# A change to a kernel

A Trainium2 kernel in raw Bass. Each change is traced through the code before it is run; then its result is given, and at the end why.

## The inputs

From the reference program:

~~~python
D_MODEL = 1024
BATCH = 1
SEQ = 1024
DEPTH = 1
DEC_BATCH = 8
DEC_SEQ = 1
PAST_LEN = 4096
PAGE_SIZE = 128
D_CONV = 512
CONV_W = 3
N_HEADS = 8
Q_LORA = 384
KV_LORA = 256
NOPE_DIM = 64
ROPE_DIM = 32
V_DIM = 64
QK_DIM = NOPE_DIM + ROPE_DIM
ROPE_BASE = 10000.0
ATTN_SCALE = QK_DIM ** -0.5
Q_BLOCK = 128
N_GROUPS = 4
EXP_PER_GROUP = 8
N_EXPERTS = N_GROUPS * EXP_PER_GROUP
TOP_K = 2
D_EXPERT = 512
MOE_BLOCK = 128
DN_ALPHA = (2 * DEPTH) ** 0.25
DN_BETA = (8 * DEPTH) ** -0.25
LN_EPS = 1e-5
RMS_EPS = 1e-6
_IN_SPLITS = (D_CONV, 2 * D_CONV, 3 * D_CONV, 3 * D_CONV + Q_LORA,
              3 * D_CONV + Q_LORA + KV_LORA, 3 * D_CONV + Q_LORA + KV_LORA + ROPE_DIM,
              3 * D_CONV + Q_LORA + KV_LORA + ROPE_DIM + D_MODEL)
IN_COLS = 3 * D_CONV + Q_LORA + KV_LORA + ROPE_DIM + 2 * D_MODEL
kernel_name = 'hybrid_conv_mla_hmoe_step'
~~~

The reference program's inputs, by name, type and shape:

~~~text
x_prompt: float32 [1, 1024, 1024]
x_sample: float32 [8, 1, 1024]
cache_ckv: float32 [1, 320, 128, 256]
cache_krope: float32 [1, 320, 128, 32]
state_conv: float32 [1, 8, 2, 512]
page_table: int32 [8, 32]
w_in: float32 [1, 1024, 4256]
conv_w: float32 [1, 3, 512]
q_norm_g: float32 [1, 384]
w_uq: float32 [1, 384, 768]
kv_norm_g: float32 [1, 256]
w_uk: float32 [1, 256, 8, 64]
w_uv: float32 [1, 256, 8, 64]
w_br_conv: float32 [1, 512, 1024]
w_br_attn: float32 [1, 512, 1024]
w_o: float32 [1, 1024, 1024]
ln1_g: float32 [1, 1024]
ln1_b: float32 [1, 1024]
router_w_group: float32 [1, 1024, 4]
router_b_group: float32 [1, 4]
router_w_expert: float32 [1, 1024, 32]
router_b_expert: float32 [1, 32]
w_gate: float32 [1, 32, 1024, 512]
w_up: float32 [1, 32, 1024, 512]
w_down: float32 [1, 32, 512, 1024]
ln2_g: float32 [1, 1024]
ln2_b: float32 [1, 1024]
~~~

## The kernel

This version passes the check below. Parts that the changes do not touch are left out, as marked.

~~~python
from contextlib import ExitStack
import numpy as np
import concourse.bass as bass
from concourse import mybir
F32 = mybir.dt.float32
I32 = mybir.dt.int32
U32 = mybir.dt.uint32
ALU = mybir.AluOpType
ACT = mybir.ActivationFunctionType
AX_X = mybir.AxisListType.X
ds = bass.ds
P = 128
D = 1024
SEQ = 1024
NS = 8
T = SEQ + NS
NT = SEQ // P + 1
KD = D // P
# ... lines 19 to 22 left out
NOPE, ROPE, VD = 64, 32, 64
# ... lines 24 to 28 left out
NLD = NPG // RT
# ... lines 30 to 32 left out
NE = NG * EG
FE = 512
ALPHA = 2.0 ** 0.25
LN_EPS, RMS_EPS = 1e-5, 1e-6
NOVER = (2 * T - 1) // P
NBLK = NE + NOVER
# ... lines 39 to 46 left out
def rows_of(t):
    return P if t < NT - 1 else NS
class Chain:
    def __init__(self, eng, sem):
        self.eng, self.sem, self.base, self.n = eng, sem, 0, 0
    def link(self, ins):
        self.n += 1
        ins.then_inc(self.sem, 1)
        self.eng.wait_ge(self.sem, self.base + self.n)
    def enter(self, i, per):
        self.base0, self.per, self.n0 = self.base + self.n, per, 0
        self.base, self.n = self.base0 + i * per, 0
    def leave(self, turns):
        assert self.n == self.per, (self.n, self.per)
        self.base, self.n = self.base0 + turns * self.per, 0
def build(nc, a):
    ctx = ExitStack()
    with ctx:
        def sem(name):
            return ctx.enter_context(nc.semaphore(name))
        arena = ctx.enter_context(nc.sbuf_tensor("arena", [P, 53200], F32))
        psum = ctx.enter_context(nc.psum_tensor("psum", [P, 8, 512], F32))
        ctx.enter_context(nc.allow_non_contiguous_dma(reason="small vectors laid out over partitions"))
        def at(off, *shape):
            n = int(np.prod(shape))
            v = arena[:, off:off + n]
            if len(shape) == 2:
                v = v.rearrange("p (a b) -> p a b", b=shape[1])
            if len(shape) == 3:
                v = v.rearrange("p (a b c) -> p a b c", b=shape[1], c=shape[2])
            return v
        class Zone:
            def __init__(self, lo, hi):
                self.o, self.hi = lo, hi
            def __call__(self, *shape):
                v = at(self.o, *shape)
                self.o += int(np.prod(shape))
                assert self.o <= self.hi, (self.o, self.hi)
                return v
        Z0, Z1, Z2, Z3, Z4, END = 0, 9216, 17472, 25664, 50240, 53200
        HALF_W = Z3 + 3 * KD * FE
        xT = at(Z0, KD, T)
        h_sb = at(Z0, NT, D)
# ... lines 90 to 154 left out
        z = Zone(cq_off, free3)
        gate_in = z(4, T)
        mT = at(Z1, KD, T)
        wo_sb = at(Z2, KD, D)
        z = Zone(HALF_W, Z4)
        xr = z(3, D)
        ln_t = z(2, D)
# ... lines 162 to 175 stand in the diff
        xg = z(2, D)
        xgT = z(2, KD, P)
        sig = z(FE)
        act_t = z(FE)
# ... lines 180 to 189 stand in the diff
        tri = z(P)
        small = z.o
        mask = z(P)
# ... lines 193 to 223 left out
        rsm = z(2, 4)
        bst = z(2, 6)
        mv = z(2, 2)
# ... lines 227 to 233 stand in the diff
        x_ld = [sem(f"x_ld{i}") for i in range(3)]
        xt_done = sem("xt_done")
        xt_act, xt_dve = sem("xt_act"), sem("xt_dve")
        w_ld = [sem(f"w_ld{i}") for i in range(6)]
# ... lines 238 to 247 left out
        NAT_OUT = [32 * ((NT - q + 1) // 2) for q in range(2)]
        nat_out = [sem("nat_out0"), sem("nat_out1")]
# ... lines 250 to 256 left out
        q_done, k_done = sem("q_done"), sem("k_done")
# ... lines 258 to 268 left out
        kn_ld = [[sem(f"kn_ld{p}{g}") for g in range(NLD)] for p in range(2)]
# ... lines 270 to 280 left out
        gate_ld, GATE_BASE = w_ld, (16, 16, 48, 16)
        sg_act = sem("sg_act")
        y_done, yc_dve, ya_dve, m_dve = sem("y_done"), sem("yc_dve"), sem("ya_dve"), sem("m_dve")
        ln1_ld = sem("ln1_ld")
        wo_done, r_dve, var_dve, sd_act = sem("wo_done"), sem("r_dve"), sem("var_dve"), sem("sd_act")
        h_dve, h_out = sem("h_dve"), sem("h_out")
        ht_done, ht_act, lg_done, lg_dve = sem("ht_done"), sem("ht_act"), sem("lg_done"), sem("lg_dve")
        pool_rt, sel_dve, gx_act = sem("pool_rt"), sem("sel_dve"), sem("gx_act")
        pos_done, oh_dve, tb_done, blk_dve = sem("pos_done"), sem("oh_dve"), sem("tb_done"), sem("blk_dve")
        we_ld = [[sem(f"we_ld{p}{m}") for m in range(3)] for p in range(2)]
        xg_ld = [sem("xg_ld0"), sem("xg_ld1")]
# ... lines 292 to 307 stand in the diff
        FB = 2
        def fill_ps(rows=P, lo=0):
            return psum[lo:lo + rows, FB:FB + 3, 0:SP3]
# ... lines 311 to 315 left out
        PRE_FILLS, N_FILLS = 24, 12 * 3 * KD
# ... lines 317 to 335 left out
        def _(sp):
            def load_x(t):
# ... lines 338 to 341 left out
                sp.dma_start(x_in[0:r, t % 3, :], src).then_inc(x_ld[t % 3], 16)
            for t in range(2):
                load_x(t)
            def load_w(slot, col, n=P, at_=0):
                sp.dma_start(wring[:, slot, :, at_:at_ + n], w_in[:, :, col:col + n]).then_inc(w_ld[slot], 16)
# ... lines 347 to 359 left out
            def load_head(h):
                sp.dma_start(wuq[:, :, 0:QK], w_uq[:, :, ds(h * QK, QK)]).then_inc(wuq_ld, 16)
                sp.dma_start(wuq[:, :, QK:QK + 16], w_uq[:, :, ds(h * QK + NOPE + 16, 16)]).then_inc(wuq_ld, 16)
# ... lines 363 to 374 left out
            for t in range(NT):
# ... lines 376 to 381 left out
                sp.dma_start(o1, nat[0:r, t % 2, 0:CL]).then_inc(nat_out[t % 2], 16)
                sp.dma_start(o2, nat[0:r, t % 2, CL:CL + ROPE]).then_inc(nat_out[t % 2], 16)
            with sp.Fori(0, NH // 2 - 1) as i:
                for par in range(2):
                    h = 2 * i + par
                    sp.wait_ge(k_done, h + 1)
# ... lines 388 to 390 left out
            sp.wait_ge(k_done, NH - 1)
# ... lines 392 to 406 left out
            def load_branch(j, par):
                for g, w in enumerate((w_bc, w_ba)):
                    sp.dma_start(wring[:, 2 * par + g, 0:4, :], w[:, :, ds(j * P, P)]).then_inc(wgate_ld[2 * par + g], 16)
                    sp.dma_start(gate_in[:, 2 * par + g, :], gates[ds(j, 1), g, :, :].rearrange("a p n -> (a p) n")).then_inc(gate_ld[2 * par + g], 16)
# ... lines 411 to 425 left out
            sp.wait_ge(m_dve, KD)
            def load_residual(t):
                src = a["x_prompt"][0, t * P:(t + 1) * P, :] if t < NT - 1 else a["x_sample"][:, 0, :]
                sp.dma_start(xr[0:rows_of(t), t % 3, :], src).then_inc(x_ld[t % 3], 16)
# ... lines 430 to 432 left out
            sp.dma_start(ln1g, a["ln1_g"][0].partition_broadcast(P)).then_inc(ln1_ld, 16)
            sp.dma_start(ln1b, a["ln1_b"][0].partition_broadcast(P)).then_inc(ln1_ld, 16)
            sp.dma_start(w_r[:, :, 0:NG], rw("router_w_group")).then_inc(ln1_ld, 16)
            sp.dma_start(w_r[:, :, NG:NG + NE], rw("router_w_expert")).then_inc(ln1_ld, 16)
# ... lines 437 to 443 stand in the diff
                    if used:
                        sp.wait_ge((g_done, u_done, d_done)[m], e - 1)
                    sp.dma_start(we[par][m], w).then_inc(we_ld[par][m], 16)
            load_expert(0, 0, used=False)
            for t in range(NT):
                sp.wait_ge(h_dve, t + 1)
# ... lines 450 to 463 stand in the diff
                with sp.Fori(0, NOVER) as o:
                    on = sp.value_load(ov_on[0:1, ds(o, 1)].bitcast(I32), min_val=0, max_val=1)
                    with sp.If(on):
                        e = sp.value_load(ov_e[0:1, ds(o, 1)].bitcast(I32), min_val=0, max_val=NE - 1)
# ... lines 468 to 484 stand in the diff
        @block.gpsimd
        def _(pool):
            pool.memset(ident, 0.0).then_inc(pool_const, 1)
# ... lines 488 to 493 left out
            pool.affine_select(out=ident, in_=ident, compare_op=ALU.not_equal, fill=1.0, base=0,
                               pattern=[[-1, P]], channel_multiplier=1).then_inc(pool_const, 1)
            pool.affine_select(out=mask, in_=mask, compare_op=ALU.is_ge, fill=NEG, base=0,
                               pattern=[[-1, P]], channel_multiplier=1).then_inc(pool_const, 1)
            pool.affine_select(out=tri, in_=tri, compare_op=ALU.is_gt, fill=0.0, base=0,
                               pattern=[[1, P]], channel_multiplier=-1).then_inc(pool_const, 1)
# ... lines 500 to 508 left out
            pool.dma_start(pt_i.bitcast(I32), a["page_table"].rearrange("b (g q) -> q (b g)", q=RT)).then_inc(idx_i, 16)
            pool.memset(sel, 1.0).then_inc(pool_sel, 1)
            pool.iota(row_i.bitcast(I32), pattern=[[0, 1]], base=0, channel_multiplier=1).then_inc(pool_sel, 1)
            pool.wait_ge(pool_sel, 1)
            RW = P // RT
            pool.affine_select(out=sel, in_=sel, compare_op=ALU.is_ge, fill=0.0, base=0, pattern=[[1, P]], channel_multiplier=-RW).then_inc(pool_sel, 1)
            pool.wait_ge(pool_sel, 3)
            pool.affine_select(out=sel, in_=sel, compare_op=ALU.is_ge, fill=0.0, base=RW - 1, pattern=[[-1, P]], channel_multiplier=RW).then_inc(pool_sel, 1)
# ... lines 517 to 519 left out
            kr_rows = a["cache_krope"][0].rearrange("n (s r) c -> (n s) (r c)", r=RT)
            def load_cache(b):
                for g in range(NLD):
# ... lines 523 to 531 stand in the diff
            load_cache(0)
            pool.wait_ge(ot_done, NQ)
            load_cache(1)
# ... lines 535 to 537 left out
            pool.wait_ge(small_left, OUT_LEFT)
            pool.wait_ge(ue_out, 32)
            pool.wait_ge(m_dve, KD)
# ... lines 541 to 581 stand in the diff
            pe.wait_ge(pool_const, NPC)
            for t in range(NT):
                r = rows_of(t)
                pe.wait_ge(x_ld[t % 3], 16 * (t // 3 + 1))
# ... lines 586 to 607 left out
            for n in range(NPRE):
# ... lines 609 to 612 left out
                else:
                    slot = n if n < SUM_KV else n - 1
                    pe.wait_ge(w_ld[slot], 48 if slot == 2 else 16)
# ... lines 616 to 621 left out
                if n == SUM_KV + 2:
                    pe.wait_ge(pool_sel, 4)
                    pe.wait_ge(idx_f, 1)
                    mm(psum[:, 7, 0:NS * NLD], sel, pt_f, start=True, stop=True).then_inc(idx_done, 1)
# ... lines 626 to 880 left out
            def router(t):
                r = rows_of(t)
                pe.wait_ge(h_dve, t + 1)
# ... lines 884 to 892 left out
                ins.then_inc(lg_done, 1)
            pe.wait_ge(m_dve, KD)
            pe.wait_ge(wuv_ld, 32)
            out_proj(0)
            pe.wait_ge(ln1_ld, 96)
# ... lines 898 to 903 left out
            mm(psum[:, 0, 0:NT * NE], tri, every(m12), start=True, stop=False)
            mm(psum[:, 0, 0:NT * NE], ones, every(cum[:, 0:NT, :]), start=False, stop=True)
            mm(psum[:, 1, 0:NE], ones, cum[:, NT, :], start=True, stop=True).then_inc(pos_done, 1)
            for n in range(2 * NT):
                r = rows_of(n % NT)
                pe.wait_ge(oh_dve, n // OH + 1)
                ins = mm(psum[:, 2, 0:NBLK], oh_row[0:r, n, :], oh_blk[0:r, n, :], start=(n == 0), stop=(n == 2 * NT - 1))
# ... lines 911 to 917 stand in the diff
                    ins = mm(psum[:, bank, :], xgT[:, xpar, k, :], w[:, k, :], start=(k == 0), stop=(k == KD - 1))
# ... lines 919 to 925 stand in the diff
                    for n in range(2):
                        ins = mm(psum[:, 5 + n, :], hhT[:, par, k, :], w[:, k, n * 512:(n + 1) * 512], start=(k == 0), stop=(k == 3))
                return ins
            def expert(e, half, par, first=False, last=False):
                pe.wait_ge(we_ld[par][0], 16 * half + 16)
# ... lines 931 to 934 left out
                pe.wait_ge(we_ld[par][1], 16 * half + 16)
                pe.wait_ge(hu_dve, e)
                up(3, we[par][1], par).then_inc(u_done, 1)
                if not last:
                    pe.wait_ge(xg_ld[1 - par], 16 * (half + par) + 16)
                    turn_block(1 - par).then_inc(te_done, 1)
                if not first:
                    pe.wait_ge(we_ld[1 - par][2], 16 * (half + par - 1) + 16)
                    pe.wait_ge(th_act, e)
                    pe.wait_ge(y_act, e - 1)
                    pe.wait_ge(y_dve, e - 1)
                    down(we[1 - par][2], 1 - par).then_inc(d_done, 1)
                pe.wait_ge(hu_dve, e + 1)
# ... lines 948 to 953 stand in the diff
            with pe.Fori(0, NE // 2 - 1) as i:
                expert(2 * i + 1, i, 1)
                expert(2 * i + 2, i + 1, 0)
            expert(NE - 1, NE // 2 - 1, 1, last=True)
            pe.wait_ge(we_ld[1][2], 16 * (NE // 2))
            pe.wait_ge(th_act, NE)
            pe.wait_ge(y_act, NE - 1)
            pe.wait_ge(y_dve, NE - 1)
            down(we[1][2], 1).then_inc(d_done, 1)
            pe.wait_ge(y_act, NE)
            pe.wait_ge(y_dve, NE)
            with pe.If(pe.value_load(ov_on[0:1, 0:1].bitcast(I32), min_val=0, max_val=1)):
                with pe.Fori(0, NOVER) as o:
                    on = pe.value_load(ov_on[0:1, ds(o, 1)].bitcast(I32), min_val=0, max_val=1)
                    with pe.If(on):
                        pe.wait_ge(ox_ld, 16 * o + 16)
                        pe.wait_ge(y_act, NE + o)
                        turn_block(0).then_inc(te_done, 1)
                        pe.wait_ge(te_act, NE + o + 1)
                        pe.wait_ge(ow_ld, 48 * o + 48)
# ... lines 974 to 976 left out
                        turn_hidden(0).then_inc(th_done, 1)
                        pe.wait_ge(th_act, NE + o + 1)
                        down(we[0][2], 0).then_inc(d_done, 1)
        @block.scalar
        def _(act):
# ... lines 982 to 986 left out
            for k, dsts in enumerate((((0, ckvT[:, 0, :]), (1, ckvT[:, 1, :])), ((4, cqT[:, 0, :]), (5, cqT[:, 1, :]), (6, cqT[:, 2, :])))):
                for n, dst in dsts:
                    act.wait_ge(proj_done, n + 1)
                    nc.scalar.copy(third(dst), bset(n % 2)).then_inc(setev[n % 2], 1)
                act.wait_ge(setev[1], (SUM_KV, SUM_Q)[k] // 2 + 1)
                nc.scalar.activation(rs[:, k, :], rs[:, k, :], ACT.Sqrt).then_inc(std_ready, 1)
            for t in range(NT):
                r = rows_of(t)
                if t < NQ:
                    act.wait_ge(v_done, t + 1)
                    nc.scalar.copy(v_sb[:, t, :, 0:VD], psum[:, t % 2, :].rearrange("p (h d) -> p h d", d=VD)).then_inc(v_act, 1)
                act.wait_ge(nat_done, t + 1)
                if t >= 2:
                    act.wait_ge(nat_out[t % 2], 32 * (t // 2))
                nc.scalar.copy(nat[0:r, t % 2, :], psum[0:r, 6 + t % 2, 0:CL + ROPE]).then_inc(nat_ev, 1)
            def take_qk(h, par):
                act.wait_ge(q_done, h + 1)
                nc.scalar.copy(third(qT[:, par, :]), fill_ps()).then_inc(fill_act, 1)
                act.wait_ge(k_done, h + 1)
                nc.scalar.copy(kT[0:NOPE, par, :], scores_ps[0:NOPE, :]).then_inc(k_act, 1)
# ... lines 1007 to 1038 left out
            def keys_left(b, g):
                act.wait_ge(kt_done, NKG * b + g + 1)
                nc.scalar.copy(kt_s[g // 2 % 2][:, 0, g % 2, :, :], psum[:, 0, :].rearrange("p (r n) -> p r n", n=P)).then_inc(kt_act, 1)
            def rope_turned(b, half):
                act.wait_ge(krt_done, 2 * b + half + 1)
                nc.scalar.copy(krt_s[:, half, :], psum[:, 5, :]).then_inc(krt_act, 1)
# ... lines 1045 to 1048 left out
            def probs_left(b):
                act.wait_ge(spt_done, b + 1)
                nc.scalar.copy(s_probT[:, 0:4, :, :].rearrange("p g q h -> p (g q h)"), psum[:, 6, :]).then_inc(spt_left, 1)
# ... lines 1052 to 1080 left out
            nc.scalar.activation(c_w[0:NS], c_dif[0:NS], ACT.Exp, scale=SCALE).then_inc(small_left, 1)
            act.wait_ge(ue_done, 1)
            nc.scalar.copy(uend_nat[0:10, :], psum[0:10, 1, :]).then_inc(ue_ev, 1)
            with act.Fori(0, KD // 2) as i:
                for par in range(2):
                    for g in range(2):
                        act.wait_ge(gate_ld[2 * par + g], GATE_BASE[2 * par + g] + 16 * i + 16)
                        nc.scalar.activation(gate_in[:, 2 * par + g, :], gate_in[:, 2 * par + g, :], ACT.Sigmoid).then_inc(sg_act, 1)
            for t in range(NT):
                r = rows_of(t)
                act.wait_ge(var_dve, t + 1)
                nc.scalar.activation(rsm[0:r, t % 2, 1:2], rsm[0:r, t % 2, 0:1], ACT.Sqrt).then_inc(sd_act, 1)
                act.wait_ge(ht_done, t + 1)
                if t >= 2:
                    act.wait_ge(lg_done, t - 1)
# ... lines 1096 to 1101 stand in the diff
                for n in banks:
                    ins = nc.scalar.copy(xgT[:, par, 4 * n:4 * n + 4, :].rearrange("p k n -> p (k n)"), psum[:, n, :])
                return ins
            def gate_sig():
# ... lines 1106 to 1123 stand in the diff
                if not last:
# ... lines 1125 to 1146 stand in the diff
                    with act.If(on):
                        act.wait_ge(te_done, NE + o + 1)
                        rows_turned(0, (0, 1)).then_inc(te_act, 1)
                        act.wait_ge(g_done, NE + o + 1)
                        gate_sig().then_inc(gs_act, 1)
                        act.wait_ge(th_done, NE + o + 1)
# ... lines 1153 to 1176 stand in the diff
        def _(dve):
            chain = Chain(dve, dve_chain)
            link = chain.link
            tt, stt = nc.vector.tensor_tensor, nc.vector.scalar_tensor_tensor
            for t in range(NT):
                r = rows_of(t)
# ... lines 1183 to 1195 left out
            for k, (xs, g, n, width, at_step) in enumerate(((ckvT, kvg, 2, CL, SUM_KV), (cqT, qg, 3, QL_, SUM_Q))):
                if k == 1:
# ... lines 1198 to 1204 left out
                    nc.vector.tensor_copy(pt_f, pt_i.bitcast(I32)).then_inc(idx_f, 1)
                    for c in range(3):
                        if c == 2:
                            dve.wait_ge(idx_done, 1)
                            nc.vector.tensor_scalar(cache_idx.bitcast(I32), psum[:, 7, 0:NS * NLD], float(P // RT), row_f, ALU.mult, ALU.add).then_inc(idx_ready, 1)
# ... lines 1210 to 1212 left out
                nc.vector.tensor_scalar(third(rs[:, k, :]), bset(1), 1.0 / width, RMS_EPS, ALU.mult, ALU.add).then_inc(setev[1], 1)
# ... lines 1214 to 1222 left out
            def rotate(h, par, pair):
# ... lines 1224 to 1227 left out
                tt(q[NOPE:QK, :], q[NOPE:QK, :], rope_tmp[NOPE:QK, :], ALU.add).then_inc(q_dve, 1)
# ... lines 1229 to 1396 left out
            ts = nc.vector.tensor_scalar
            def stats(v, r, s):
                link(nc.vector.bn_stats(bst[0:r, 0, :], v[:, 0:512]))
                link(nc.vector.bn_stats(bst[0:r, 1, :], v[:, 512:D]))
                link(nc.vector.bn_aggr(mv[0:r, s, :], bst[0:r]))
                return ts(rsm[0:r, s, 0:1], mv[0:r, s, 1:2], LN_EPS, None, ALU.add)
            def norm1(t):
# ... lines 1404 to 1414 left out
                tt(h_sb[0:r, t, :], v, ln1b[0:r], ALU.add).then_inc(h_dve, 1)
            def choose(t):
                r = rows_of(t)
                dve.wait_ge(lg_done, t + 1)
                lgt, let = psum[0:r, 6 + t % 2, 0:NG], psum[0:r, 6 + t % 2, NG:NG + NE]
                tt(lg[0:r, 0:NG], lgt, r_bias[0:r, 0:NG], ALU.add)
                tt(le[0:r], let, r_bias[0:r, NG:NG + NE], ALU.add).then_inc(lg_dve, 1)
# ... lines 1422 to 1435 left out
                tt(cum[:, t + 1, :], cum[:, t, :], m12[:, t, :], ALU.add).then_inc(sel_dve, 1)
                dve.wait_ge(sel_dve, t + 1)
            dve.wait_ge(ln1_ld, 96)
# ... lines 1439 to 1443 left out
            dve.wait_ge(pos_done, 1)
# ... lines 1445 to 1461 left out
            link(stt(out=r_d, in0=over_t(iota_f[:, 0:NE]), scalar=float(P), in1=r_pos, op0=ALU.mult, op1=ALU.add))
            link(tt(r_d, r_d, r_t, ALU.add))
            for k, m in enumerate((m1, m2)):
                link(tt(r_t, r_d, m, ALU.mult))
                link(nc.vector.tensor_reduce(d_f[:, k, :], r_t, AX_X, ALU.add))
            link(nc.vector.tensor_copy(slot_of.bitcast(I32), d_f))
            link(ts(row_i2.bitcast(I32), slot_of.bitcast(I32), P - 1, None, ALU.bitwise_and))
            link(ts(blk_i.bitcast(I32), slot_of.bitcast(I32), 7, None, ALU.logical_shift_right))
# ... lines 1470 to 1478 stand in the diff
                   wide(row_f2, P)[:, n:n + OH, :], ALU.is_equal).then_inc(oh_dve, 1)
            over_o = lambda v: v.rearrange("p (o e) -> p o e", o=1).broadcast_to([P, NOVER, NE])
            link(tt(o_cmp, over_o(total), iota_f[:, 0:NOVER].rearrange("p (o e) -> p o e", e=1).broadcast_to([P, NOVER, NE]), ALU.is_le))
# ... lines 1482 to 1497 stand in the diff
                dve.wait_ge(gm_dve, e + 1)
                dve.wait_ge(u_done, e + 1)
                tt(hid[:, par, :], act_t, psum[:, 3, :], ALU.mult).then_inc(hu_dve, 1)
# ... lines 1501 to 1524 stand in the diff
                    on = dve.value_load(ov_on[0:1, ds(o, 1)].bitcast(I32), min_val=0, max_val=1)
                    with dve.If(on):
                        dve.wait_ge(gs_act, NE + o + 1)
                        tt(act_t, sig, psum[:, 2, :], ALU.mult).then_inc(gm_dve, 1)
                        dve.wait_ge(gm_dve, NE + o + 1)
                        dve.wait_ge(u_done, NE + o + 1)
                        tt(hid[:, 0, :], act_t, psum[:, 3, :], ALU.mult).then_inc(hu_dve, 1)
# ... lines 1532 to 1546 stand in the diff
                link(nc.vector.reciprocal(rsm[0:r, s, 2:3], rsm[0:r, s, 1:2]))
# ... lines 1548 to 1554 stand in the diff
            for t in range(NT):
                if t + 1 < NT:
                    summed(t + 1)
# ... lines 1558 to 1561 left out
INS = ["x_prompt", "x_sample", "cache_ckv", "cache_krope", "state_conv", "page_table", "w_in", "conv_w", "q_norm_g",
# ... lines 1563 to 1567 left out
def rope_tables():
    pos = np.concatenate([np.arange(SEQ), np.full(NS, PAST)]).astype(np.float32)
    half = ROPE // 2
# ... lines 1571 to 1588 left out
~~~

## The check

Each version is built for the chip and then run in the instruction-level simulator with its race detector on. The run must end, and the outputs must be finite and agree with the reference within bounds. A version can fail by a data race, a semaphore race, a deadlock, NaN or inf, wrong values, a read of memory that it has not written, or a refusal by the build. The simulator fills memory that was never written with NaN and refuses most reads of bytes that still belong to an earlier tile. The race detector takes semaphore waits and drains, with what follows from them, as order. Queue order serves between TensorE's matmuls and transposes, except in the row-tile case below; on another engine it does not order a compute instruction's write after an earlier compute instruction's read, whatever the distance. It also counts as data races, when nothing orders them, two engines on one PSUM bank and 32-partition quadrant, reads included; two matmuls from different row tiles of one tiling mode into one bank and quadrant; and two Pool instructions in which different Q7 cores both read or both write the same 16 partitions, the cores being counted from each operand's start partition. A wait on an engine's compute instruction covers its earlier compute instructions. Most reads of SBUF or PSUM bytes last written under another tensor's name are refused, padding included.

## Change 1, to the kernel above

~~~diff
--- before.py
+++ after.py
@@ -162,14 +162,7 @@
         ln1g, ln1b = z(D), z(D)
         hT = z(2, KD, P)
         w_r = z(KD, NG + NE)
-        r_pos, r_d, r_t = z(NT, NE), z(NT, NE), z(NT, NE)
-        iota_i, iota_f = z(P), z(P)
-        oh_row = xr.rearrange("p a d -> p (a d)")[:, 0:2 * NT * P].rearrange("p (n c) -> p n c", c=P)
-        oh_blk = ln_t.rearrange("p a d -> p (a d)")[:, 0:2 * NT * NBLK].rearrange("p (n c) -> p n c", c=NBLK)
-        extra, skip, ob = z(NE), z(NE), z(2, NE)
-        o_cmp = z(NOVER, NE)
-        row_i2, blk_i = z(2, NT), z(2, NT)
-        row_f2, blk_f = z(2, NT), z(2, NT)
+        ah = z(2, D)
         z = Zone(Z3, Z4)
         we = [(z(KD, FE), z(KD, FE), z(4, D)) for _ in range(2)]
         z = Zone(Z1, Z3)
@@ -180,10 +173,16 @@
         hid = z(2, FE)
         hhT = z(2, 4, P)
         yo = z(2, D)
-        z = Zone(HALF_W, Z4)
-        y1, y2 = z(3, D), z(3, D)
-        fin = z(4, D)
-        ln2g, ln2b = z(D), z(D)
+        oh_at = z.o
+        oh_row = z(2 * NT, P)
+        oh_blk, oh_w = z(2 * NT, NBLK), z(2 * NT, NBLK)
+        r_pos, r_d, r_t = z(NT, NE), z(NT, NE), z(NT, NE)
+        extra, skip, ob = z(NE), z(NE), z(2, NE)
+        o_cmp = z(NOVER, NE)
+        row_i2, blk_i = z(2, NT), z(2, NT)
+        row_f2, blk_f = z(2, NT), z(2, NT)
+        fin = h_sb
+        ln2g, ln2b = at(oh_at, D), at(oh_at + D, D)
         z = Zone(Z4, END)
         ident = z(P)
         ones = z(P)
@@ -227,7 +226,9 @@
         wts, p_sum = z(2, NT), z(NT)
         d_f, slot_of = z(2, NT), z(2, NT)
         tok_i, tok_f = z(NT), z(NT)
-        blk_tok = z(NBLK)
+        iota_i, iota_f = z(P), z(P)
+        blk_tok, w_slot = z(NBLK), z(NBLK)
+        pad_row, blk_pad = z(1), z(NBLK)
         ov_f, ov_e, ov_on = z(NOVER), z(NOVER), z(NOVER)
         consts_in = sem("consts_in")
         pool_const = sem("pool_const")
@@ -292,16 +293,18 @@
         te_done, te_act, te_dve = sem("te_done"), sem("te_act"), sem("te_dve")
         g_done, u_done, gs_act, gm_dve, hu_dve = sem("g_done"), sem("u_done"), sem("gs_act"), sem("gm_dve"), sem("hu_dve")
         th_done, th_act, d_done, y_act, y_dve = sem("th_done"), sem("th_act"), sem("d_done"), sem("y_act"), sem("y_dve")
-        y_out = [sem("y_out0"), sem("y_out1")]
-        ow_ld, ox_ld, ov_out, fill_out = sem("ow_ld"), sem("ox_ld"), sem("ov_out"), sem("fill_out")
-        wt_rdy = sem("wt_rdy")
-        y1_act, sum_dve, nb_dve, n_act = sem("y1_act"), sem("sum_dve"), sem("nb_dve"), sem("n_act")
-        g_dve, f_pool = sem("g_dve"), sem("f_pool")
-        yg_ld, YG_BASE = xg_ld + kn_ld[0][0:1], [16 * (NE // 2)] * 2 + [32 * (NS // 2)]
-        f_out, F_BASE = nat_out + y_out, NAT_OUT + [16 * (NE // 2)] * 2
+        rows_out, sums_whole = sem("rows_out"), sem("sums_whole")
+        xg_clear = sem("xg_clear")
+        ow_ld, ox_ld, ov_out = sem("ow_ld"), sem("ox_ld"), sem("ov_out")
+        wt_rdy, ws_done, ws_dve = sem("wt_rdy"), sem("ws_done"), sem("ws_dve")
+        nb_dve, n_act = sem("nb_dve"), sem("n_act")
+        g_dve, f_pool, f_out = sem("g_dve"), sem("f_pool"), sem("f_out")
+        f_ld = x_ld + w_ld
+        F_BASE = [16 * 2 * (NT // 3)] * 3 + [b + 16 * (KD // 2) for b in GATE_BASE] + [16, 16]
+        ah_act, ah_out = sem("ah_act"), [sem("ah_out0"), sem("ah_out1")]
         gates = nc.dram_tensor("gates", (KD, 2, P, T), F32).ap()
         h_rows = nc.dram_tensor("h_rows", (T, D), F32).ap()
-        y_slots = nc.dram_tensor("y_slots", (NBLK * P, D), F32).ap()
+        sums = nc.dram_tensor("sums", (T + P, D), F32).ap()
         block = ctx.enter_context(nc.Block())
         NQ = SEQ // P
         scores_ps = psum[:, 0:2, :].rearrange("p b n -> p (b n)")
@@ -437,7 +440,7 @@
             sp.dma_start(r_bias[:, 0:NG], a["router_b_group"][0].partition_broadcast(P)).then_inc(ln1_ld, 16)
             sp.dma_start(r_bias[:, NG:NG + NE], a["router_b_expert"][0].partition_broadcast(P)).then_inc(ln1_ld, 16)
             def weights(e):
-                one = lambda n: a[n][0, ds(e, 1)].rearrange("o (k p) n -> p (o k) n", p=P)
+                one = lambda n: a[n][0, ds(e, 1)].rearrange("o (p k) n -> p (o k) n", p=P)
                 return one("w_gate"), one("w_up"), one("w_down")
             def load_expert(e, par, used=True):
                 for m, w in enumerate(weights(e)):
@@ -450,14 +453,15 @@
                 sp.dma_start(h_rows[t * P:t * P + rows_of(t), :], h_sb[0:rows_of(t), t, :]).then_inc(h_out, 16)
                 if t + 3 < NT:
                     load_residual(t + 3)
-            sp.wait_ge(blk_dve, 1)
+            sp.wait_ge(lg_done, NT)
+            sp.wait_ge(h_dve, NT)
             for q in range(2):
-                sp.wait_ge(xg_ld[q], 16)
+                sp.wait_ge(ah_out[q], 16 * ((NT - q + 1) // 2))
             load_expert(1, 1, used=False)
             with sp.Fori(0, NE // 2 - 1) as i:
                 for par in range(2):
                     load_expert(2 * i + 2 + par, par)
-            sp.wait_ge(d_done, NE)
+            sp.wait_ge(ws_dve, 1)
             sp.dma_start(ln2g, a["ln2_g"][0].partition_broadcast(P)).then_inc(ln1_ld, 16)
             sp.dma_start(ln2b, a["ln2_b"][0].partition_broadcast(P)).then_inc(ln1_ld, 16)
             with sp.If(sp.value_load(ov_on[0:1, 0:1].bitcast(I32), min_val=0, max_val=1)):
@@ -468,17 +472,21 @@
                         sp.wait_ge(d_done, NE + o)
                         for m, w in enumerate(weights(e)):
                             sp.dma_start(we[0][m], w).then_inc(ow_ld, 16)
+            sp.wait_ge(sums_whole, 1)
+            sp.wait_ge(h_out, 16 * NT)
+            for t in range(NT):
+                r = rows_of(t)
+                sp.dma_start(fin[0:r, t, :], sums[t * P:t * P + r, :]).then_inc(f_ld[t], 16)
             for t in range(NT):
                 sp.wait_ge(f_pool, t + 1)
                 dst = a["y_prompt"][0, t * P:(t + 1) * P, :] if t < NT - 1 else a["y_sample"][:, 0, :]
-                sp.dma_start(dst, fin[0:rows_of(t), t % 4, :]).then_inc(f_out[t % 4], 16)
+                sp.dma_start(dst, fin[0:rows_of(t), t, :]).then_inc(f_out, 16)
             sp.wait_ge(h_out, 16 * NT)
             sp.wait_ge(ue_out, 32)
             sp.wait_ge(pass_out, 16)
             for q in range(2):
                 sp.wait_ge(nat_out[q], NAT_OUT[q])
-            for q in range(4):
-                sp.wait_ge(f_out[q], F_BASE[q] + 16 * ((NT - q + 3) // 4))
+            sp.wait_ge(f_out, 16 * NT)
             for q in range(2):
                 sp.wait_ge(gate_out[q], 16 * NH)
         N_CONST, NPC = 8, 9
@@ -523,9 +531,6 @@
                     off = bass.IndirectOffsetOnAxis(ap=cache_idx[:, b * NLD + g:b * NLD + g + 1].bitcast(U32), axis=0)
                     pool.indirect_dma_start(kn[b % 2][:, g, :, :].rearrange("p r c -> p (r c)"), None, ckv_rows, off).then_inc(kn_ld[b % 2][g], 16)
                     pool.indirect_dma_start(kr_in[b % 2][:, g, :], None, kr_rows, off).then_inc(kn_ld[b % 2][g], 16)
-            for o in range(NOVER):
-                pool.wait_ge(k_done, o // 2 + 1)
-                pool.dma_start(y_slots[(NE + o) * P:(NE + o + 1) * P, :], a["x_prompt"][0, 0:P, :]).then_inc(fill_out, 16)
             pool.wait_ge(idx_ready, 1)
             pool.wait_ge(o_dve, NQ * NH)
             pool.wait_ge(gate_out[0], 16 * NH)
@@ -541,41 +546,48 @@
             for v, c in ((m1, 0.0), (m2, 0.0), (m12, 0.0), (cum[:, 0, :], 0.0), (gx, 0.0), (lg, -3e38)):
                 pool.memset(v, c).then_inc(pool_rt, 1)
             pool.iota(iota_i.bitcast(I32), pattern=[[1, P]], base=0, channel_multiplier=0).then_inc(pool_rt, 1)
-            pool.iota(tok_i.bitcast(I32), pattern=[[P, NT]], base=0, channel_multiplier=1).then_inc(pool_rt, 1)
+            pool.iota(tok_i.bitcast(I32), pattern=[[P, NT]], base=1, channel_multiplier=1).then_inc(pool_rt, 1)
             def gather_block(blk, par, loaded):
                 off = bass.IndirectOffsetOnAxis(ap=blk_tok[:, blk:blk + 1].bitcast(U32), axis=0)
-                pool.indirect_dma_start(xg[:, par, :], None, h_rows, off).then_inc(loaded, 16)
+                pool.indirect_dma_start(xg[:, par, :], None, h_rows, off, bounds_check=T - 1, oob_is_err=False).then_inc(loaded, 16)
+            def add_rows(blk, par, out):
+                off = bass.IndirectOffsetOnAxis(ap=blk_tok[:, blk:blk + 1].bitcast(U32), axis=0)
+                pool.indirect_dma_start(sums, off, yo[:, par, :], None, compute_op=ALU.add).then_inc(out, 16)
+            pool.wait_ge(pos_done, 1)
+            pool.memset(xg, 0.0).then_inc(xg_clear, 1)
+            pool.wait_ge(xg_clear, 1)
             pool.wait_ge(blk_dve, 1)
             pool.wait_ge(h_out, 16 * NT)
-            for e in range(NE):
-                if e >= 2:
-                    pool.wait_ge(te_done, e - 1)
-                gather_block(e, e % 2, xg_ld[e % 2])
+            for q in range(2):
+                pool.wait_ge(ah_out[q], 16 * ((NT - q + 1) // 2))
+            for e in range(NE + 4):
+                if e < NE:
+                    if e >= 2:
+                        pool.wait_ge(te_done, e - 1)
+                    gather_block(e, e % 2, xg_ld[e % 2])
+                if e >= 4:
+                    pool.wait_ge(y_act, e - 3)
+                    pool.wait_ge(y_dve, e - 3)
+                    if e >= 5:
+                        pool.wait_ge(rows_out, 16 * (e - 4))
+                    add_rows(e - 4, e % 2, rows_out)
             pool.wait_ge(te_done, NE)
+            pool.wait_ge(rows_out, 16 * NE)
             with pool.If(pool.value_load(ov_on[0:1, 0:1].bitcast(I32), min_val=0, max_val=1)):
                 for o in range(NOVER):
                     with pool.If(pool.value_load(ov_on[0:1, o:o + 1].bitcast(I32), min_val=0, max_val=1)):
                         if o > 0:
                             pool.wait_ge(te_done, NE + o)
                         gather_block(NE + o, 0, ox_ld)
+                        pool.wait_ge(y_act, NE + o + 1)
+                        add_rows(NE + o, 0, ov_out)
                         pool.wait_ge(ov_out, 16 * o + 16)
-                pool.wait_ge(blk_dve, 1)
-            pool.wait_ge(fill_out, 16 * NOVER)
-            for q in range(2):
-                pool.wait_ge(y_out[q], 16 * (NE // 2))
-            for t in range(NT + 3):
-                if t < NT:
-                    if t >= 3:
-                        pool.wait_ge(sum_dve, t - 2)
-                    r = rows_of(t)
-                    for k, y in enumerate((y1, y2)):
-                        off = bass.IndirectOffsetOnAxis(ap=slot_of[0:r, k, t:t + 1].bitcast(U32), axis=0)
-                        pool.indirect_dma_start(y[0:r, t % 3, :], None, y_slots, off).then_inc(yg_ld[t % 3], 16)
-                if t >= 3:
-                    r = rows_of(t - 3)
-                    v = fin[0:r, (t - 3) % 4, :]
-                    pool.wait_ge(g_dve, t - 2)
-                    pool.tensor_tensor(v, v, ln2b[0:r], ALU.add).then_inc(f_pool, 1)
+            pool.memset(pad_row, 0.0).then_inc(sums_whole, 1)
+            pool.wait_ge(ln1_ld, 96 + 32)
+            for t in range(NT):
+                v = fin[0:rows_of(t), t, :]
+                pool.wait_ge(g_dve, t + 1)
+                pool.tensor_tensor(v, v, ln2b[0:rows_of(t)], ALU.add).then_inc(f_pool, 1)
         @block.tensor
         def _(pe):
             mm = nc.tensor.matmul
@@ -911,7 +923,7 @@
             ins.then_inc(tb_done, 1)
             def turn_block(par):
                 for k in range(KD):
-                    ins = nc.tensor.transpose(psum[:, k // 4, (k % 4) * P:(k % 4 + 1) * P], xg[:, par, k * P:(k + 1) * P], ident)
+                    ins = nc.tensor.transpose(psum[:, k // 4, (k % 4) * P:(k % 4 + 1) * P], xg[:, par, k:D:KD], ident)
                 return ins
             def up(bank, w, xpar):
                 for k in range(KD):
@@ -919,7 +931,7 @@
                 return ins
             def turn_hidden(par):
                 for k in range(4):
-                    ins = nc.tensor.transpose(psum[:, 4, k * P:(k + 1) * P], hid[:, par, k * P:(k + 1) * P], ident)
+                    ins = nc.tensor.transpose(psum[:, 4, k * P:(k + 1) * P], hid[:, par, k:FE:4], ident)
                 return ins
             def down(w, par):
                 for k in range(4):
@@ -948,6 +960,11 @@
                 pe.wait_ge(th_act, e)
                 turn_hidden(par).then_inc(th_done, 1)
             pe.wait_ge(blk_dve, 1)
+            pe.wait_ge(wt_rdy, 1)
+            for n in range(2 * NT):
+                r = rows_of(n % NT)
+                ins = mm(psum[:, 7, 0:NBLK], oh_row[0:r, n, :], oh_w[0:r, n, :], start=(n == 0), stop=(n == 2 * NT - 1))
+            ins.then_inc(ws_done, 1)
             pe.wait_ge(xg_ld[0], 16)
             turn_block(0).then_inc(te_done, 1)
             expert(0, 0, 0, first=True)
@@ -1096,6 +1113,11 @@
                 for n in range(2):
                     ins = nc.scalar.copy(hT[:, t % 2, 4 * n:4 * n + 4, 0:r], psum[:, 4 + n, :].rearrange("p (k n) -> p k n", n=P)[:, :, 0:r])
                 ins.then_inc(ht_act, 1)
+                if t >= 2:
+                    act.wait_ge(ah_out[t % 2], 16 * (t // 2))
+                nc.scalar.mul(ah[0:r, t % 2, :], h_sb[0:r, t, :], ALPHA).then_inc(ah_act, 1)
+                act.wait_ge(ah_act, t + 1)
+                act.dma_start(sums[t * P:t * P + r, :], ah[0:r, t % 2, :]).then_inc(ah_out[t % 2], 16)
             act.wait_ge(sel_dve, NT)
             nc.scalar.activation(gx, gx, ACT.Exp).then_inc(gx_act, 1)
             def rows_turned(par, banks):
@@ -1106,18 +1128,14 @@
                 return nc.scalar.activation(sig, psum[:, 2, :], ACT.Sigmoid)
             def hidden_turned(par):
                 return nc.scalar.copy(hhT[:, par, :, :].rearrange("p k n -> p (k n)"), psum[:, 4, :])
-            def slots_out(blk, par, out):
-                act.dma_start(y_slots[ds(blk * P, P), :], yo[:, par, :]).then_inc(out, 16)
-            def down_out(e, half, par, reuse=True):
+            def weighted(blk, par, n):
+                return nc.scalar.activation(yo[:, par, n * 512:(n + 1) * 512], psum[:, 5 + n, :], ACT.Copy, scale=w_slot[:, ds(blk, 1)])
+            def down_out(e, par, reuse=True):
                 act.wait_ge(d_done, e + 1)
                 if reuse:
-                    act.wait_ge(y_out[par], 16 * half)
-                nc.scalar.copy(yo[:, par, 0:512], psum[:, 5, :]).then_inc(y_act, 1)
-            def store(e, par):
-                act.wait_ge(y_act, e + 1)
-                act.wait_ge(y_dve, e + 1)
-                slots_out(e, par, y_out[par])
-            def act_expert(e, half, par, first=False, last=False, reuse=True):
+                    act.wait_ge(rows_out, 16 * (e - 1))
+                weighted(e, par, 0).then_inc(y_act, 1)
+            def act_expert(e, par, first=False, last=False, reuse=True):
                 act.wait_ge(g_done, e + 1)
                 act.wait_ge(gm_dve, e)
                 gate_sig().then_inc(gs_act, 1)
@@ -1125,22 +1143,21 @@
                     act.wait_ge(te_done, e + 2)
                     rows_turned(1 - par, (0,)).then_inc(te_act, 1)
                 if not first:
-                    down_out(e - 1, half + par - 1, 1 - par, reuse)
+                    down_out(e - 1, 1 - par, reuse)
                 act.wait_ge(th_done, e + 1)
                 hidden_turned(par).then_inc(th_act, 1)
-                if not first:
-                    store(e - 1, 1 - par)
             act.wait_ge(te_done, 1)
             rows_turned(0, (0,)).then_inc(te_act, 1)
-            act_expert(0, 0, 0, first=True)
-            with act.Fori(0, NE // 2 - 1) as i:
-                act_expert(2 * i + 1, i, 1)
-                act_expert(2 * i + 2, i + 1, 0)
-            act_expert(NE - 1, NE // 2 - 1, 1, last=True)
-            down_out(NE - 1, NE // 2 - 1, 1)
-            store(NE - 1, 1)
-            for q in range(2):
-                act.wait_ge(y_out[q], 16 * (NE // 2))
+            act_expert(0, 0, first=True)
+            act.wait_ge(ws_dve, 1)
+            act_expert(1, 1, reuse=False)
+            act_expert(2, 0, reuse=False)
+            with act.Fori(1, NE // 2 - 1) as i:
+                act_expert(2 * i + 1, 1)
+                act_expert(2 * i + 2, 0)
+            act_expert(NE - 1, 1, last=True)
+            down_out(NE - 1, 1)
+            act.wait_ge(rows_out, 16 * NE)
             with act.If(act.value_load(ov_on[0:1, 0:1].bitcast(I32), min_val=0, max_val=1)):
                 with act.Fori(0, NOVER) as o:
                     on = act.value_load(ov_on[0:1, ds(o, 1)].bitcast(I32), min_val=0, max_val=1)
@@ -1153,24 +1170,13 @@
                         hidden_turned(0).then_inc(th_act, 1)
                         act.wait_ge(d_done, NE + o + 1)
                         act.wait_ge(ov_out, 16 * o)
-                        nc.scalar.copy(yo[:, 0, 0:512], psum[:, 5, :])
-                        nc.scalar.copy(yo[:, 0, 512:D], psum[:, 6, :]).then_inc(y_act, 1)
-                        act.wait_ge(y_act, NE + o + 1)
-                        slots_out(NE + o, 0, ov_out)
-            act.wait_ge(wt_rdy, 1)
-            def weighted(t):
-                r, s = rows_of(t), t % 3
-                act.wait_ge(yg_ld[t % 3], YG_BASE[t % 3] + 32 * (t // 3) + 32)
-                nc.scalar.activation(y1[0:r, s, :], y1[0:r, s, :], ACT.Copy, scale=wts[0:r, 0, t:t + 1]).then_inc(y1_act, 1)
-            weighted(0)
-            weighted(1)
+                        weighted(NE + o, 0, 0)
+                        weighted(NE + o, 0, 1).then_inc(y_act, 1)
             for t in range(NT):
                 r = rows_of(t)
-                v = fin[0:r, t % 4, :]
+                v = fin[0:r, t, :]
                 act.wait_ge(var_dve, NT + t + 1)
                 nc.scalar.activation(rsm[0:r, t % 2, 1:2], rsm[0:r, t % 2, 0:1], ACT.Sqrt).then_inc(sd_act, 1)
-                if t + 2 < NT:
-                    weighted(t + 2)
                 act.wait_ge(nb_dve, t + 1)
                 nc.scalar.activation(v, v, ACT.Identity, bias=rsm[0:r, t % 2, 3:4], scale=rsm[0:r, t % 2, 2:3]).then_inc(n_act, 1)
         @block.vector
@@ -1470,9 +1476,9 @@
             link(nc.vector.tensor_copy(row_f2, row_i2.bitcast(I32)))
             link(nc.vector.tensor_copy(blk_f, blk_i.bitcast(I32)))
             wide = lambda v, c: v.rearrange("p k (t o) -> p (k t) o", o=1).broadcast_to([P, 2 * NT, c])
-            link(tt(oh_blk, iota_f[:, 0:NBLK].rearrange("p (o c) -> p o c", o=1).broadcast_to([P, 2 * NT, NBLK]), wide(blk_f, NBLK), ALU.is_equal))
+            link(tt(oh_w, iota_f[:, 0:NBLK].rearrange("p (o c) -> p o c", o=1).broadcast_to([P, 2 * NT, NBLK]), wide(blk_f, NBLK), ALU.is_equal))
             for k in range(2):
-                link(tt(oh_blk[:, k * NT:(k + 1) * NT, :], oh_blk[:, k * NT:(k + 1) * NT, :],
+                link(tt(oh_blk[:, k * NT:(k + 1) * NT, :], oh_w[:, k * NT:(k + 1) * NT, :],
                         tok_f.rearrange("p (t o) -> p t o", o=1).broadcast_to([P, NT, NBLK]), ALU.mult))
             for n in range(0, 2 * NT, OH):
                 tt(oh_row[:, n:n + OH, :], iota_f.rearrange("p (o c) -> p o c", o=1).broadcast_to([P, OH, P]),
@@ -1482,16 +1488,18 @@
             link(nc.vector.tensor_reduce(ov_f, o_cmp, AX_X, ALU.add))
             link(ts(ov_e.bitcast(I32), ov_f, float(NE - 1), None, ALU.min))
             link(ts(ov_on.bitcast(I32), iota_f[:, 0:NOVER], total[:, NE - 1:NE], None, ALU.is_lt))
+            link(ts(pad_row, tok_f[:, 0:1], float(T), None, ALU.add))
             dve.wait_ge(tb_done, 1)
-            nc.vector.tensor_copy(blk_tok.bitcast(I32), psum[:, 2, 0:NBLK]).then_inc(blk_dve, 1)
+            link(ts(blk_pad, psum[:, 2, 0:NBLK], 0.0, pad_row, ALU.is_equal, ALU.mult))
+            stt(out=blk_tok.bitcast(I32), in0=psum[:, 2, 0:NBLK], scalar=-1.0, in1=blk_pad, op0=ALU.add, op1=ALU.add).then_inc(blk_dve, 1)
             dve.wait_ge(gx_act, 1)
             e2 = gx[:, :, NG:NG + 1].rearrange("p t o -> p (t o)")
             link(nc.vector.tensor_reduce(p_sum, gx[:, :, 0:NG], AX_X, ALU.add))
             link(ts(wts[:, 0, :], e2, 1.0, None, ALU.add))
             link(tt(wts[:, 0, :], wts[:, 0, :], p_sum, ALU.mult))
             link(nc.vector.reciprocal(wts[:, 0, :], wts[:, 0, :]))
-            tt(wts[:, 1, :], wts[:, 0, :], e2, ALU.mult).then_inc(wt_rdy, 1)
-            dve.wait_ge(wt_rdy, 1)
+            link(tt(wts[:, 1, :], wts[:, 0, :], e2, ALU.mult))
+            tt(oh_w, oh_w, wide(wts, NBLK), ALU.mult).then_inc(wt_rdy, 1)
             def swiglu(e, par):
                 dve.wait_ge(gs_act, e + 1)
                 tt(act_t, sig, psum[:, 2, :], ALU.mult).then_inc(gm_dve, 1)
@@ -1501,24 +1509,33 @@
             def rows_right(e, par):
                 dve.wait_ge(te_done, e + 1)
                 nc.vector.tensor_copy(xgT[:, par, 4:8, :].rearrange("p k n -> p (k n)"), psum[:, 1, :]).then_inc(te_dve, 1)
-            def down_right(e, half, par):
+            def down_right(e, par, reuse=True):
                 dve.wait_ge(d_done, e + 1)
-                dve.wait_ge(y_out[par], 16 * half)
-                nc.vector.tensor_copy(yo[:, par, 512:D], psum[:, 6, :]).then_inc(y_dve, 1)
+                if reuse:
+                    dve.wait_ge(rows_out, 16 * (e - 1))
+                ts(yo[:, par, 512:D], psum[:, 6, :], w_slot[:, ds(e, 1)], None, ALU.mult).then_inc(y_dve, 1)
+            def dve_expert(e, par, reuse=True):
+                dve.wait_ge(th_done, e - 1)
+                swiglu(e, par)
+                rows_right(e + 1, 1 - par)
+                down_right(e - 1, 1 - par, reuse)
+            dve.wait_ge(ws_done, 1)
+            nc.vector.tensor_copy(w_slot, psum[:, 7, 0:NBLK]).then_inc(ws_dve, 1)
             rows_right(0, 0)
             swiglu(0, 0)
             rows_right(1, 1)
-            with dve.Fori(0, NE // 2 - 1) as i:
+            dve.wait_ge(ws_dve, 1)
+            swiglu(1, 1)
+            rows_right(2, 0)
+            down_right(0, 0, reuse=False)
+            dve_expert(2, 0, reuse=False)
+            with dve.Fori(1, NE // 2 - 1) as i:
                 for par in (1, 0):
-                    e, half = (2 * i + 1, i) if par else (2 * i + 2, i + 1)
-                    dve.wait_ge(th_done, e - 1)
-                    swiglu(e, par)
-                    rows_right(e + 1, 1 - par)
-                    down_right(e - 1, half + par - 1, 1 - par)
+                    dve_expert(2 * i + 1 if par else 2 * i + 2, par)
             dve.wait_ge(th_done, NE - 2)
             swiglu(NE - 1, 1)
-            down_right(NE - 2, NE // 2 - 1, 0)
-            down_right(NE - 1, NE // 2 - 1, 1)
+            down_right(NE - 2, 0)
+            down_right(NE - 1, 1)
             dve.wait_ge(th_done, NE)
             with dve.If(dve.value_load(ov_on[0:1, 0:1].bitcast(I32), min_val=0, max_val=1)):
                 with dve.Fori(0, NOVER) as o:
@@ -1532,15 +1549,8 @@
             dve.wait_ge(ln1_ld, 96 + 32)
             def summed(t):
                 r, s = rows_of(t), t % 2
-                v = fin[0:r, t % 4, :]
-                if t >= 4:
-                    dve.wait_ge(f_out[t % 4], F_BASE[t % 4] + 16 * (t // 4))
-                dve.wait_ge(yg_ld[t % 3], YG_BASE[t % 3] + 32 * (t // 3) + 32)
-                dve.wait_ge(y1_act, t + 1)
-                stt(out=v, in0=y2[0:r, t % 3, :], scalar=wts[0:r, 1, t:t + 1], in1=y1[0:r, t % 3, :], op0=ALU.mult, op1=ALU.add).then_inc(sum_dve, 1)
-                dve.wait_ge(sum_dve, t + 1)
-                link(stt(out=v, in0=h_sb[0:r, t, :], scalar=ALPHA, in1=v, op0=ALU.mult, op1=ALU.add))
-                stats(v, r, s).then_inc(var_dve, 1)
+                dve.wait_ge(f_ld[t], F_BASE[t] + 16)
+                stats(fin[0:r, t, :], r, s).then_inc(var_dve, 1)
             def factors(t):
                 r, s = rows_of(t), t % 2
                 dve.wait_ge(sd_act, NT + t + 1)
@@ -1548,7 +1558,7 @@
                 stt(out=rsm[0:r, s, 3:4], in0=mv[0:r, s, 0:1], scalar=-1.0, in1=rsm[0:r, s, 2:3], op0=ALU.mult, op1=ALU.mult).then_inc(nb_dve, 1)
             def scaled(t):
                 r = rows_of(t)
-                v = fin[0:r, t % 4, :]
+                v = fin[0:r, t, :]
                 dve.wait_ge(n_act, t + 1)
                 tt(v, v, ln2g[0:r], ALU.mult).then_inc(g_dve, 1)
             summed(0)
~~~

### Trace

1. Hunks in order.
- The HALF_W zone loses the routing buffers and gains `ah`. The Z1 zone gains `oh_row`, `oh_blk`, `oh_w`, `r_*`. `fin = h_sb`, and `ln2g`/`ln2b` lie over `oh_row`.
- The small zone gains `iota_*`, `w_slot`, `pad_row`, `blk_pad`.
- New semaphores are `rows_out`, `sums_whole`, `xg_clear`, `ws_*`, `f_out`, `ah_*`. `f_ld` reuses `x_ld + w_ld`. DRAM `y_slots` becomes `sums` with T + P rows.
- SP: expert weights are viewed as `(p k)`, the waits before expert 1 change, and sums are loaded into `fin`.
- Pool: the fill goes, gathers get a bounds check, `add_rows` accumulates into DRAM, the final adds change.
- PE: strided transposes and a weight matmul into bank 7.
- ACT: `ah` stores and weighted evacuation. DVE: `oh_w`, padding, `w_slot`, a reduced tail.

2. Space. NT = 9, NOVER = 2063//128 = 16, NBLK = 48. In Z1, xg, xgT, sig, act_t, hid, hhT and yo take 2048+2048+512+512+1024+1024+2048 = 9216 words, so `oh_at` = 18432. The new buffers add 2304+1728+864+128+512+72 = 5608, ending at 24040 < 25664. HALF_W: 3072+2048+2048+2048+288+2048 = 11552 of 12288. The small zone grows by 353 words; its total lies in left-out lines.

3. Does the new zone overwrite live data? `oh_*` overlaps `wo_sb`, and xg overlaps `mT`. PE posts `pos_done` after its projections; `dve.wait_ge(pos_done, 1)` and `pool.wait_ge(pos_done, 1)` precede the printed writes there. `ln2g` overwrites `oh_row` after `ws_dve`, which follows the last matmul reading it.

4. Expert 1 weights overwrite xr, ln_t, hT, w_r and ah. `lg_done` NT covers hT and w_r, `h_dve` NT the norm buffers, and `ah_out` 80 and 64 the ah stores (5 and 4 tiles). The removed `blk_dve` wait guarded one-hots that have moved.

5. `ah` reuse: at t = 2, ACT waits `ah_out[0]` 16; at t = 8, 64. The ACT store waits `ah_act`. Its h_sb read follows `ht_done`, which follows `h_dve`. Rows 0..1031 of sums are written, the last tile being 1024..1031.

6. Weight layout: partition p now holds row p*8+k, and `xg[:, par, k:D:KD]` transposes feature k+8j to partition j. The two agree. Down: p*4+k against `k:FE:4` agrees too. The size-one `o` is merged across a non-adjacent stride; how the builder treats it is not shown.

7. Index arithmetic: `tok_i` has base 1, so a filled slot sums to token+1 and an empty one to 0. `pad_row` = p+1+1032. Filled: token+1−1+0. Empty: −1+p+1033 = 1032+p. The range 1032..1159 fits 1160 rows, and no index repeats in one block, as the Trainium skill's DMA page requires for accumulate scatters. Only one PSUM input goes to the `stt`, and its other input is SBUF.

8. Gather: indices above T−1 are dropped with `oob_is_err=False`, so those xg rows keep the earlier contents. The xg memset with `xg_clear` makes the first ones zero. Nothing unwritten reaches `turn_block`.

9. Weights: bank 7 was last read by `choose` on DVE, before `wt_rdy`. Eighteen matmuls start at n = 0 and stop at 17; `ws_done` then lets DVE copy. `oh_w` is read into `oh_blk` before the in-place multiply, with links between. Empty slots get weight 0.

10. Ring of yo: block 2 waits `rows_out` 16, so block 0 has been added; block 31 waits 16*30. Pool at e = 4 waits `y_act` 1 and `y_dve` 1; at e = 35 it waits 32 of each and `rows_out` 16*31. One accumulate is in flight at a time, which the same page requires. Can it lock? add_rows(b−2) follows gather(b+2), which needs `te_done` b+1, posted in expert b−1. Evacuation of block b, which needs that add, comes in expert b+1. No cycle.

11. ACT and DVE trips: blocks 0 and 1 are evacuated with reuse False, the loops cover experts 3..30, and 31 follows. Overflow: both halves are written by ACT, `y_act` sits on the second, and Pool waits `ov_out` per block. Counts agree.

12. Tail. x_ld base is 96 (three input and three residual loads each). w_ld 0..3 base is GATE_BASE+64; 4 and 5 are taken as 16, with their loads partly left out. `sums_whole` follows `rows_out` and the overflow; `h_out` guards h_sb. The chain `var_dve`, `n_act`, `g_dve`, `f_pool` orders each in-place step, and `ln1_ld` 128 guards ln2b.

13. Who writes rows 1032..1159 of `sums`? The only plain store is `act.dma_start(sums[t * P:t * P + r, :], ...)`, ending at row 1031. `add_rows` targets the padding rows with `compute_op=ALU.add`. The Trainium skill's DMA page says an accumulate reads its destination and writes it later. With 2064 assignments over 32 experts, partly empty blocks are unavoidable, so at the first `add_rows` with an empty slot the padding rows are read unwritten. A weight of 0 makes the addend 0, but NaN plus 0 is NaN.

14. Does the result of step 13 reach an output? `fin` loads only rows 0..1031, so the output values would stay right. The fault is therefore the read itself. The removed loop filled `y_slots` of unused overflow blocks, rows that `slot_of` need not name, which suggests that unwritten DRAM behind an indirect access does matter. No printed line fills the padding of `sums`.

15. Ranking: orders, counts, layout and indices hold on the printed lines. The one certain irregularity is the accumulate into never-written padding rows, met at the first partly empty block on every schedule. It would likely be refused as a read of unwritten memory; the chance of passing rests on the simulator letting a discarded accumulate destination through. NaN on the way is the neighbouring label.

Verdict before the run: it reads memory that it has not written, or goes out of bounds (chance of passing: 40 in 100).

### Result

The version passed the check. It also gave the right result on a Trainium2 chip.

## Why change 1 passed

A near version failed with a semaphore race:

~~~text
SemaphoreRace: Activation (I-6136) waits for semaphore $253 ah_out >= 16, which can be met by Activation (I-6120) (incremented it to 16) and also by Activation (I-6128) (incremented it to 32): on hardware the wait may pass after either.
~~~

From that version to this one (the hunks that bear on the fault; 3 others are left out):

~~~diff
--- before.py
+++ after.py
@@ -302,5 +302,5 @@
         f_ld = x_ld + w_ld
         F_BASE = [16 * 2 * (NT // 3)] * 3 + [b + 16 * (KD // 2) for b in GATE_BASE] + [16, 16]
-        ah_act, ah_out = sem("ah_act"), sem("ah_out")
+        ah_act, ah_out = sem("ah_act"), [sem("ah_out0"), sem("ah_out1")]
         gates = nc.dram_tensor("gates", (KD, 2, P, T), F32).ap()
         h_rows = nc.dram_tensor("h_rows", (T, D), F32).ap()
@@ -456,5 +456,6 @@
             sp.wait_ge(lg_done, NT)
             sp.wait_ge(h_dve, NT)
-            sp.wait_ge(ah_out, 16 * NT)
+            for q in range(2):
+                sp.wait_ge(ah_out[q], 16 * ((NT - q + 1) // 2))
             load_expert(1, 1, used=False)
             with sp.Fori(0, NE // 2 - 1) as i:
@@ -559,5 +559,6 @@
             pool.wait_ge(blk_dve, 1)
             pool.wait_ge(h_out, 16 * NT)
-            pool.wait_ge(ah_out, 16 * NT)
+            for q in range(2):
+                pool.wait_ge(ah_out[q], 16 * ((NT - q + 1) // 2))
             for e in range(NE + 4):
                 if e < NE:
@@ -1113,8 +1115,8 @@
                 ins.then_inc(ht_act, 1)
                 if t >= 2:
-                    act.wait_ge(ah_out, 16 * (t - 1))
+                    act.wait_ge(ah_out[t % 2], 16 * (t // 2))
                 nc.scalar.mul(ah[0:r, t % 2, :], h_sb[0:r, t, :], ALPHA).then_inc(ah_act, 1)
                 act.wait_ge(ah_act, t + 1)
-                act.dma_start(sums[t * P:t * P + r, :], ah[0:r, t % 2, :]).then_inc(ah_out, 16)
+                act.dma_start(sums[t * P:t * P + r, :], ah[0:r, t % 2, :]).then_inc(ah_out[t % 2], 16)
             act.wait_ge(sel_dve, NT)
             nc.scalar.activation(gx, gx, ACT.Exp).then_inc(gx_act, 1)
~~~

The printed risk is the two-slot ring `ah`, whose stores ACT issues with `.then_inc(ah_out[t % 2], 16)`. From t = 2 the write of `ah` waits `ah_out[t % 2]` for `16 * (t // 2)`. At t = 2, `ah_out[0]` has only store 0 behind it, and store 2 is issued after that wait. At t = 8, stores 0, 2, 4 and 6 give 64. So each threshold has one set of increments that can meet it.

The near version kept one `ah_out`. Its message says a wait for 16 can be met by I-6120 (to 16) and also by I-6128 (to 32). The only ACT wait for 16 is that of t = 2, and the first two increments are the stores of t = 0 and t = 1, both issued before it. The rule comes from the message, and the Trainium skill's DMA page supports it: two DMAs in flight on one semaphore can fill each other's count, hence one semaphore per in-flight slot. The lines `sem("ah_out0"), sem("ah_out1")`, with the wait `act.wait_ge(ah_out[t % 2], 16 * (t // 2))`, close it; the final waits on SP and Pool become 80 and 64.

The accumulate into padding rows 1032 to 1159 did no harm: `fin` loads only rows 0 to 1031, and nothing printed reads the others except the accumulates themselves.

The trace in hindsight. Steps 14 and 15 went wrong. Step 13 found that `sums` rows 1032 to 1159 have no plain store, which is true, and step 15 then expected `compute_op=ALU.add` on them to be refused as an unwritten read. The pass shows it was not refused; how the simulator treats those bytes is not stated. Step 14 rightly saw that `sums[t * P:t * P + r, :]` ends at row 1031, so whatever the padding holds reaches no output. Its conclusion that the fault is the read itself was false, and step 15 and the verdict repeat it. Its further inference from the removed `y_slots` fill was a guess about a different buffer with a different reader.

Step 5 gave the right counts (16 at t = 2, 64 at t = 8) but did not ask whether another store in flight could meet the wait, which is the question the near version failed on. Step 4's counts, 80 and 64, are right, as are the space sums of 24040 and 11552 and the yo ring in step 10. The pass thus rests on steps the trace had, but the split of `ah_out` was never named as the deciding line.

To carry over. When a change adds a ring of DMA stores, check that each increment a wait does not count is ordered after that wait or after the increments it counts; a semaphore per slot in flight is one way to get this. When scratch rows of an F32 DRAM tensor, as those of `sums` here, take discarded accumulates, trace whether any later access other than the accumulates reads them before calling that a failure.
